# A change to a kernel

A Trainium2 kernel in Tile. Each change is traced through the code before it is run; then its result is given, and at the end why.

## The inputs

From the reference program:

~~~python
D_MODEL = 1024
BATCH = 1
SEQ = 256
DEPTH = 2
GRID_W = 64
CTX_LEN = 256
CHUNK = 128
EPS = 1e-6
ROPE_THETA = 10000.0
N_MOD = 9
A_WIDTH = D_MODEL // 2
A_GROUPS = 8
A_GROUP_DIM = A_WIDTH // A_GROUPS
ATT_HEADS = 8
ATT_KV_HEADS = 2
ATT_GROUP = ATT_HEADS // ATT_KV_HEADS
ATT_HEAD_DIM = (D_MODEL // 2) // ATT_HEADS
ATT_Q = ATT_HEADS * ATT_HEAD_DIM
ATT_KV = ATT_KV_HEADS * ATT_HEAD_DIM
EVEN_IN = 2 * A_WIDTH + ATT_Q + 2 * ATT_KV
EVEN_CAT = A_WIDTH + ATT_Q
ML_HEADS = 8
ML_QK_DIM = (D_MODEL // 2) // ML_HEADS
ML_V_DIM = D_MODEL // ML_HEADS
ML_QK = ML_HEADS * ML_QK_DIM
ML_V = ML_HEADS * ML_V_DIM
CONV_WIDTH = 3
ODD_IN = 2 * ML_QK + 2 * ML_V + 4 * ML_HEADS
FFN_HIDDEN = ((8 * D_MODEL // 3 + 127) // 128) * 128
N_EVEN = (DEPTH + 1) // 2
N_ODD = DEPTH // 2
kernel_name = "hybrid_gmlp_gqa_mlstm_dit_trunk"
_drawn_inputs = setup_inputs
def setup_inputs(seed: int = 0) -> dict:
    key = jax.random.key(seed)
    ks = jax.random.split(key, 24)
    def nrm(k, shape, scale=1.0):
        return jax.random.normal(k, shape, jnp.float32) * scale
    d, f = D_MODEL, FFN_HIDDEN
    gi = nrm(ks[18], (N_ODD, 2, ML_HEADS), 0.1)
    gf = jnp.linspace(3.0, 6.0, ML_HEADS, dtype=jnp.float32) + nrm(ks[19], (N_ODD, 2, ML_HEADS), 0.1)
    ml_gate_b = jnp.stack([gi[:, 0], gf[:, 0], gi[:, 1], gf[:, 1]], axis=1).reshape(N_ODD, 4 * ML_HEADS)
    return {
        "x": nrm(ks[0], (BATCH, SEQ, d)),
        "c": nrm(ks[1], (BATCH, d)),
        "ctx": nrm(ks[2], (BATCH, CTX_LEN, d)),
        "c_ctx": nrm(ks[3], (d,)),
        "mod_w": nrm(ks[4], (DEPTH, d, N_MOD * d), 0.5 * d ** -0.5),
        "mod_b": nrm(ks[5], (DEPTH, N_MOD * d), 0.1),
        "norm_g": 1.0 + nrm(ks[6], (DEPTH, 3, d), 0.1),
        "ffn_w13": nrm(ks[7], (DEPTH, 2, d, 2 * f), d ** -0.5),
        "ffn_w2": nrm(ks[8], (DEPTH, 2, f, d), f ** -0.5),
        "ab_w_in": nrm(ks[9], (N_EVEN, d, EVEN_IN), d ** -0.5),
        "ab_gate_norm_g": 1.0 + nrm(ks[10], (N_EVEN, A_WIDTH), 0.1),
        "ab_spatial_w": nrm(ks[11], (N_EVEN, A_GROUPS, CHUNK, CHUNK), CHUNK ** -0.5),
        "ab_spatial_b": 1.0 + nrm(ks[12], (N_EVEN, A_GROUPS, CHUNK), 0.1),
        "ab_q_norm_g": 1.0 + nrm(ks[13], (N_EVEN, ATT_HEAD_DIM), 0.1),
        "ab_k_norm_g": 1.0 + nrm(ks[14], (N_EVEN, ATT_HEAD_DIM), 0.1),
        "ab_w_out": nrm(ks[15], (N_EVEN, EVEN_CAT, d), EVEN_CAT ** -0.5),
        "ml_w_in": nrm(ks[16], (N_ODD, d, ODD_IN), d ** -0.5),
        "ml_conv_w": nrm(ks[17], (N_ODD, CONV_WIDTH, 2 * ML_QK), CONV_WIDTH ** -0.5),
        "ml_gate_b": ml_gate_b,
        "ml_out_norm_g": 1.0 + nrm(ks[20], (N_ODD, ML_V), 0.1),
        "ml_w_out": nrm(ks[21], (N_ODD, ML_V, d), ML_V ** -0.5),
        "final_norm_g": 1.0 + nrm(ks[22], (d,), 0.1),
    }
def setup_inputs(seed=0):
    import zlib
    import numpy as np
    out = dict(_drawn_inputs(seed))
    spreads = {}
    factors = {'ab_gate_norm_g': 3.298,
     'ab_spatial_b': 3.44,
     'ab_q_norm_g': 8.0,
     'ab_k_norm_g': 8.0,
     'ml_out_norm_g': 3.347}
    for name, (base, spread) in spreads.items():
        noise = np.random.default_rng([zlib.crc32(name.encode()), seed]).standard_normal(out[name].shape)
        drawn = base * np.exp(spread * noise) if base else spread * noise
        out[name] = jnp.asarray(drawn.astype(out[name].dtype))
    for name, factor in factors.items():
        out[name] = (out[name] * factor).astype(out[name].dtype)
    return out
~~~

## The kernel

This version passes the check below. Parts that the changes do not touch are left out, as marked.

~~~python
from contextlib import ExitStack
import concourse.bass as bass
import concourse.tile as tile
from concourse import mybir
from concourse.masks import make_identity
from concourse._compat import with_exitstack
F32 = mybir.dt.float32
F32R = mybir.dt.float32r
AF = mybir.ActivationFunctionType
ALU = mybir.AluOpType
AX = mybir.AxisListType
PSUM = bass.MemoryType.PSUM
P = 128
D = 1024
KD = D // P
T = 512
HT = 256
FH = 2816
KF = FH // P
EPS = 1e-6
HD = 64
LEAD = 60
FINK = 15
RAWPOKES = (8, 16)
OGS = {6: 2, 7: 2, 8: 2, 9: 0}
OGN = 1
POKES = (1, 3)
# ... lines 28 to 55 left out
):
# ... lines 57 to 61 left out
    const = ctx.enter_context(tc.tile_pool(name="const", bufs=1))
    zp = ctx.enter_context(tc.tile_pool(name="zp", bufs=1))
    rawp = ctx.enter_context(tc.tile_pool(name="rawp", bufs=4))
    whp = ctx.enter_context(tc.tile_pool(name="whp", bufs=4))
    tmp = ctx.enter_context(tc.tile_pool(name="tmp", bufs=2))
    mm = ctx.enter_context(tc.tile_pool(name="mm", bufs=4, space=PSUM))
    aux = ctx.enter_context(tc.tile_pool(name="aux", bufs=4, space=PSUM))
    def bank(name="ps"):
        return mm.tile([P, 512], F32, tag="mm", name=name)
    def abank(name="pa"):
        return aux.tile([P, 512], F32, tag="aux", name=name)
    def wraw(src, k0, nk, c0, ncol, p=None):
        raw = (p or rawp).tile([P, 2048], F32, tag="raw", name="raw", bufs=7 if p else 4)
        v = raw[:, : nk * ncol].rearrange("p (k c) -> p k c", c=ncol)
        nc.sync.dma_start(
            out=v,
            in_=src[k0 * P : (k0 + nk) * P, c0 : c0 + ncol].rearrange("(k p) c -> p k c", p=P),
        )
        return v
    def wsplit(view, a, b):
        hi_t = whp.tile([P, 1024], F32R, tag="whi", name="whi")
        lo_t = whp.tile([P, 1024], F32R, tag="wlo", name="wlo")
        hi = hi_t[:, : a * b].rearrange("p (a b) -> p a b", b=b)
        lo = lo_t[:, : a * b].rearrange("p (a b) -> p a b", b=b)
        act.copy(hi, view)
        dve.tensor_tensor(lo, view, hi.bitcast(F32), op=ALU.subtract)
        return hi, lo
    def mm3(ps, ah, al, bh, bl, start, stop):
        pe.matmul(ps, ah, bh, start=start, stop=False)
        pe.matmul(ps, ah, bl, start=False, stop=False)
        pe.matmul(ps, al, bh, start=False, stop=stop)
    def tr(out_ps, in_sb, n=P):
        pe.transpose(out_ps, in_sb, ident[:n, :n])
    def rstd_of(dst, src, scale):
        n = dst.shape[-1]
        dve.tensor_scalar(dst, src, scale, EPS, op0=ALU.mult, op1=ALU.add)
        pool.tensor_tensor(dst, dst, mhalf[: dst.shape[0], :n], op=ALU.pow)
    ident = const.tile([P, P], F32, name="ident")
    make_identity(nc, ident)
    ones = const.tile([P, P], F32, name="ones")
    dve.memset(ones, 1.0)
    mhalf = const.tile([P, 16], F32, name="mhalf")
    dve.memset(mhalf, -0.5)
    xstack = ctx.enter_context(ExitStack())
    xin = xstack.enter_context(tc.tile_pool(name="xin", bufs=4))
    xts = []
    for t in range(4):
        src = x[0] if t < 2 else cx[0]
        xt = xin.tile([P, D], F32, tag="xt", name="xt")
        nc.sync.dma_start(out=xt, in_=src[(t % 2) * P : (t % 2 + 1) * P, :])
        xts.append(xt)
    rows = tmp.tile([100, P], F32, tag="rows", name="rows", bufs=1)
# ... lines 114 to 118 left out
    nc.sync.dma_start(out=rows[96:100], in_=gate_g[0].rearrange("(r p) -> r p", p=P))
    cols_ps = abank("cols_ps")
    tr(cols_ps[:, :100], rows, 100)
    cols = const.tile([P, 100], F32, name="cols")
    dve.tensor_copy(cols, cols_ps[:, :100])
    s_st = const.tile([P, KD, 32], F32, name="s_st")
# ... lines 125 to 131 left out
    modb = const.tile([P, 2, 72], F32, name="modb")
    for l in range(2):
        br = xin.tile([72, P], F32, tag="brows", name="brows", bufs=2)
        nc.sync.dma_start(out=br, in_=mod_b[l].rearrange("(r p) -> r p", p=P))
        bp = abank("modb_ps")
        tr(bp[:, :72], br, 72)
        dve.tensor_copy(modb[:, l], bp[:, :72])
    modT = [const.tile([P, 72, 2], F32, name=f"modT{l}") for l in range(2)]
    def mod_load(l, r, p=None):
        return wraw(mod_w[l], 0, KD, r * 256, 256, p)
    def mod_round(l, r, raw):
        ps = abank("mod_ps")
        for i in range(4):
            for j in range(4):
# ... lines 146 to 154 left out
        sb = tmp.tile([P, P], F32, tag="mod_sb", name="mod_sb", bufs=1)
        act.copy(sb, ps[:, :P])
        pt = abank("modT_ps")
        tr(pt[:, :P], sb)
        part = tmp.tile([P, 2, 2], F32, tag="mod_part", name="mod_part")
        pv = pt[:, :P].rearrange("p (k b c) -> p k b c", k=2, b=2)[:, :, :, 0:2]
        bb = modb[:, l, 2 * r : 2 * r + 2].unsqueeze(2).to_broadcast([P, 2, 2])
        dve.tensor_tensor(part, pv[:, 0], bb, op=ALU.add)
        dve.tensor_tensor(modT[l][:, 2 * r : 2 * r + 2, :], pv[:, 1], part, op=ALU.add)
    filler = []
    current = [None]
    turn = [None]
    hidp = [None]
    def mod_round_dve(l, r, hp):
        acc = hp.tile([P, 2, 512], F32, tag="mod_acc", name="mod_acc", bufs=1)
        for kh in range(2):
            raw = wraw(mod_w[l], 4 * kh, 4, r * 512, 512)
            for k in range(4):
                for v in range(2):
                    s1 = s_st[:, 4 * kh + k, v : v + 1]
                    if kh == 0 and k == 0:
                        dve.tensor_scalar(acc[:, v], raw[:, k], s1, None, op0=ALU.mult)
                    else:
                        dve.scalar_tensor_tensor(acc[:, v], raw[:, k], s1, acc[:, v], op0=ALU.mult, op1=ALU.add)
                yield
        ps = abank("mod_ps")
        for j in range(4):
            v, hf = j // 2, j % 2
            pe.matmul(
                ps[32 * j : 32 * (j + 1), :256],
                ones[:, 0:32],
                acc[:, v, hf * 256 : (hf + 1) * 256],
                start=True,
                stop=True,
                tile_position=(0, 32 * j),
            )
        sb = tmp.tile([P, T], F32, tag="sil", name="mod_sb2", bufs=3)
        act.copy(sb[:, :256], ps[:, :256])
        pt = abank("modT_ps")
        for b in range(2):
            tr(pt[:, b * P : (b + 1) * P], sb[:, b * P : (b + 1) * P])
        dve.tensor_tensor(
            modT[l][:, 4 * r : 4 * r + 4, :].rearrange("p (h b) v -> p h b v", h=2),
            pt[:, :256].rearrange("p (b v h c) -> p h b v c", b=2, v=2, h=2)[:, :, :, :, 0],
            modb[:, l, 4 * r : 4 * r + 4].rearrange("p (h b) -> p h b", h=2).unsqueeze(3).to_broadcast([P, 2, 2, 2]),
            op=ALU.add,
        )
    def fill(n=1, more=True):
        for _ in range(n):
            while True:
                if current[0] is None:
                    if not filler:
                        return
                    turn[0] = filler.pop(0)
                    current[0] = mod_round_dve(*turn[0], hidp[0])
                with tc.high_priority(offset=LEAD):
                    done = next(current[0], "end") == "end"
                if done:
                    current[0] = None
                    if n == 1 and not more:
                        return
                    continue
                break
    def mvec(l, v):
        while current[0] is not None or filler:
            nxt_round = turn[0] if current[0] is not None else filler[0]
            if nxt_round > (l, v * 2 + 1):
                break
            fill(1)
        return modT[l][:, v * 8 : (v + 1) * 8, :]
    def new_z(n=T):
        return tuple(zp.tile([P, KD, T + 2], F32R, tag=tag, name=tag)[:, :, :n] for tag in ("zhi", "zlo"))
    def stats_from(acc, half):
        part, last = acc["sum"], acc["last"][half]
        st = abank("st_ps")
        for t in range(2):
            c0 = half * HT + t * P
            pe.matmul(st[:, t : t + 1], part[:, c0 : c0 + P], ones[:, 0:1], start=True, stop=False)
            pe.matmul(st[:, t : t + 1], last[:, t * P : (t + 1) * P], ones[:, 0:1], start=False, stop=True)
        return st[:, 0:2]
    pend = []
    def poke():
        if pend:
            pend.pop(0)()
    def settle():
        while pend:
            poke()
    def rstd(ssq):
        rs = tmp.tile([P, 2], F32, tag="rs", name="rs")
        rstd_of(rs, ssq, 1.0 / D)
        return rs
    def spread(rs):
        bc = abank("bc_ps")
        for t in range(2):
            dg = tmp.tile([P, P], F32, tag="diag", name="diag")
            dve.tensor_scalar(dg, ident, rs[:, t : t + 1], None, op0=ALU.mult)
            pe.matmul(bc[:, t * P : (t + 1) * P], ones, dg, start=True, stop=True)
        return bc
    def norm_z(l, i, half, bc, A, ks, z):
        B = mvec(l, 3 * i)
        sl = slice(half * HT, (half + 1) * HT)
        for k in ks:
            t = tmp.tile([P, HT], F32, tag="nt", name="nt", bufs=3)
# ... lines 258 to 261 left out
            dve.scalar_tensor_tensor(
# ... lines 263 to 265 left out
                z[0][:, k, sl].bitcast(F32),
                op0=ALU.add,
                op1=ALU.subtract,
            )
    def norm_A(A, l, i, ks):
        n = ks.stop - ks.start
        dve.scalar_tensor_tensor(
            A[:, ks],
            mvec(l, 3 * i + 1)[:, ks],
            1.0,
            ng[:, l, i, ks].unsqueeze(2).to_broadcast([P, n, 2]),
            op0=ALU.add,
            op1=ALU.mult,
        )
    def new_A(l, i):
        A = tmp.tile([P, KD, 2], F32, tag="normA", name="normA")
        norm_A(A, l, i, slice(0, KD))
        return A
    def resid(acc, d, ps, c0, n, gate):
        for half in range(2):
            a, b = max(c0, half * HT), min(c0 + n, (half + 1) * HT)
            if a >= b:
                continue
            dve.scalar_tensor_tensor(
                hT[:, d, a:b],
                ps[:, a - c0 : b - c0],
                gate[:, d, half : half + 1],
                hT[:, d, a:b],
                op0=ALU.mult,
                op1=ALU.add,
            )
        part = acc["sum"]
        if d == 0:
            act.activation(part[:, c0 : c0 + n], hT[:, d, c0 : c0 + n], AF.Square)
        elif d < KD - 1:
            sq = tmp.tile([P, T], F32, tag="sil", name="sq", bufs=3)
            act.activation(sq[:, :n], hT[:, d, c0 : c0 + n], AF.Square)
            dve.tensor_tensor(part[:, c0 : c0 + n], part[:, c0 : c0 + n], sq[:, :n], op=ALU.add)
        else:
            sq = tmp.tile([P, HT], F32, tag="sil", name="sqlast", bufs=3)
            act.activation(sq[:, :n], hT[:, d, c0 : c0 + n], AF.Square)
            acc["last"][c0 // HT] = sq
    def new_acc():
        return {"sum": tmp.tile([P, T], F32, tag="acc", name="acc", bufs=1), "last": {}}
    class Next:
        def __init__(self, l, i, halves=2):
            self.l, self.i, self.halves = l, i, halves
            self.z = None
        def prep(self):
            if self.z is None:
                self.z = new_z(T if self.halves == 2 else T + 2)
                self.A = new_A(self.l, self.i)
        def feature(self, d):
            if self.halves == 2:
                return
            if self.z is None:
                self.prep()
                B = mvec(self.l, 3 * self.i)[:, :, 0:1].to_broadcast([P, KD, 2])
# ... lines 324 to 327 left out
            t = tmp.tile([P, HT], F32, tag="nt", name="nt", bufs=3)
# ... lines 329 to 331 left out
        def half(self, acc, half):
# ... lines 333 to 336 left out
            def stats():
                got["rs"] = rstd(stats_from(acc, half))
            def scale():
                bc = spread(got["rs"])
                if self.halves == 1:
                    self.bc = hidp[0].tile([P, HT], F32, name="bcs")
                    act.copy(self.bc, bc[:, :HT])
                norm_z(self.l, self.i, half, bc, self.A, range(KD), self.z)
            pend.extend([stats, scale])
    class Final:
        def __init__(self):
            self.hg = None
            self.ps = {}
        def feature(self, d):
            if self.hg is None:
                self.hg = zp.tile([P, KD, T + 2], F32, tag="zhi", name="hg")
                self.ot = zp.tile([P, KD, T + 2], F32, tag="zlo", name="ot")
            dve.tensor_scalar(self.hg[:, d, :HT], hT[:, d, :HT], fing[:, d : d + 1], None, op0=ALU.mult)
        def turn(self, hf):
            for t in range(2):
                pt = abank("out_ps")
                for j in range(4):
                    tr(pt[:, j * P : (j + 1) * P], self.hg[:, hf * 4 + j, t * P : (t + 1) * P])
                self.ps[hf, t] = pt
        def finish(self, acc):
            rs = rstd(stats_from(acc, 0))
            self.turn(1)
            for hf in range(2):
                for t in range(2):
                    o = self.ot[:, hf * 2 + t, :512]
                    if t == 0:
                        act.activation(o, self.ps[hf, t], AF.Copy, scale=rs[:, t : t + 1])
                    else:
                        dve.tensor_scalar(o, self.ps[hf, t], rs[:, t : t + 1], None, op0=ALU.mult)
                    nc.sync.dma_start(out=out[0, t * P : (t + 1) * P, hf * 512 : (hf + 1) * 512], in_=o)
    def ffn(l, i, z, N, parts, nxt, fill13=0, fill2=0, first=None, raw=None, final=None):
        acc = new_acc()
        nf = [0.0]
        def tick(n):
            nf[0] += n
            while nf[0] >= 1.0:
                nf[0] -= 1.0
                fill(1)
        with tc.tile_pool(name=f"hid{l}{i}", bufs=1) as hp:
            hidp[0] = hp
            hh = hp.tile([P, KF, N], F32R, name="hh")
            hl = hp.tile([P, KF, N], F32R, name="hl")
            def hidden(f, pg, pu):
                sil = tmp.tile([P, T], F32, tag="sil", name="sil", bufs=3)
                act.activation(sil[:, :N], pg[:, :N], AF.Silu)
                dve.tensor_tensor(sil[:, :N], sil[:, :N], pu[:, :N], op=ALU.mult)
                act.copy(hh[:, f], sil[:, :N])
                dve.tensor_tensor(hl[:, f], sil[:, :N], hh[:, f].bitcast(F32), op=ALU.subtract)
            def hidden_raw(f, pg, pu):
                col = hp.tile([P, 2], F32, tag="col", name="col", bufs=2)
                gu = hp.tile([P, 2, HT], F32, tag="gu", name="gu", bufs=2)
                for n, ps in enumerate((pg, pu)):
                    dve.tensor_copy(col[:, n : n + 1], ps[:, HT : HT + 1])
                    dve.tensor_tensor(gu[:, n], ps[:, :HT], raw.bc, op=ALU.mult)
                sil = tmp.tile([P, T], F32, tag="sil", name="sil", bufs=3)
                act.activation(sil[:, :HT], gu[:, 0], AF.Silu, bias=col[:, 0:1])
                dve.scalar_tensor_tensor(sil[:, :HT], gu[:, 1], col[:, 1:2], sil[:, :HT], op0=ALU.add, op1=ALU.mult)
                act.copy(hh[:, f], sil[:, :HT])
                dve.tensor_tensor(hl[:, f], sil[:, :HT], hh[:, f].bitcast(F32), op=ALU.subtract)
            for cc in range(KF // 2):
                if cc == 0 and first is not None:
                    for j in range(2):
                        hidden(j, first[0][2 * j], first[0][2 * j + 1])
                    continue
                if cc == 1 and first is not None:
                    rg, ru = first[1]
                    hidden(2, first[0][4], first[0][5])
                else:
                    rg = wraw(w13[l, i], 0, KD, cc * 256, 256)
                    ru = wraw(w13[l, i], 0, KD, FH + cc * 256, 256)
                if cc == 0:
                    ws = [wsplit(r[:, :, j * P : (j + 1) * P], KD, P) for j in range(2) for r in (rg, ru)]
                    pss = [bank() for _ in range(4)]
                    if raw is not None:
                        order = [(a, k) for k in range(6) for a in (0, 1)]
                        order += [(a, k) for a in (0, 1) for k in (6, 7)]
# ... lines 418 to 428 left out
                    for n, (c0, c1) in enumerate(parts):
# ... lines 430 to 434 left out
                        for a, k in order:
                            if a == 0 and k in POKES:
                                poke()
                            mm3(
# ... lines 439 to 443 left out
                else:
                    for j in range(2):
                        if cc == 1 and j == 0 and first is not None:
                            continue
                        pss = []
                        for r in (rg, ru):
                            wh, wl = wsplit(r[:, :, j * P : (j + 1) * P], KD, P)
                            ps = abank("ps") if raw is not None and cc == 1 else bank()
                            for k in range(KD):
                                mm3(ps[:, :N], wh[:, k], wl[:, k], z[0][:, k, :N], z[1][:, k, :N], k == 0, k == KD - 1)
                            pss.append(ps)
                        hidden(cc * 2 + j, *pss)
                        tick(fill13)
            gate = tmp.tile([P, KD, 2], F32, tag="gate", name="gate")
            dve.tensor_scalar(gate, mvec(l, 2 + 6 * i), 0.5, None, op0=ALU.mult)
            for dp in range(KD // 2):
                last = dp == KD // 2 - 1
                for half, (c0, c1) in enumerate([(0, HT), (HT, T)] if last and N == T else [(0, N)]):
                    pss = [bank() for _ in range(2)]
                    for k0, nk in ((0, 8), (8, 7), (15, 7)):
                        if final is not None and last and k0 == FINK:
                            final.turn(0)
                        r = wraw(w2[l, i], k0, nk, dp * 256, 256)
                        for j in range(2):
                            wh, wl = wsplit(r[:, :, j * P : (j + 1) * P], nk, P)
                            for k in range(nk):
                                kk = k0 + k
                                if half == 1 and j == 0 and kk in (2, 6):
                                    poke()
                                mm3(
                                    pss[j][:, c0:c1], wh[:, k], wl[:, k],
                                    hh[:, kk, c0:c1], hl[:, kk, c0:c1], kk == 0, kk == KF - 1,
                                )
                        if not last:
                            tick(fill2)
                        elif half == 0 and k0 == 0:
                            while current[0] is not None:
                                fill(1, more=False)
                    for j in range(2):
                        resid(acc, dp * 2 + j, pss[j][:, c0:c1], c0, c1 - c0, gate)
                        if final is not None:
                            final.feature(dp * 2 + j)
                    if last and nxt is not None:
                        nxt.half(acc, half)
            if final is not None:
                final.finish(acc)
    def fm_weights(src, c0):
        r = wraw(src, 0, KD, c0, 256)
        return [wsplit(r[:, :, j * P : (j + 1) * P], KD, P) for j in range(2)]
    def fm_body(ws, z, N, consume, between=None):
        for j in range(2):
            wh, wl = ws[j]
            ps = bank()
            for k in range(KD):
                mm3(ps[:, :N], wh[:, k], wl[:, k], z[0][:, k, :N], z[1][:, k, :N], k == 0, k == KD - 1)
                if k == 3 and N == T:
                    yield
                if k == 3 and between is not None:
                    between()
            consume(j, ps[:, :N])
            yield
    def tm_weights(src, c0):
        r = wraw(src, 0, KD, c0, 256)
        return [wsplit(r[:, 4 * s : 4 * s + 4, :], 4, 256) for s in range(2)]
    def tm_tile(ws, t, z, consume, between=None):
        ps = bank()
        o = ps[:, :256]
        sl = slice(t * P, (t + 1) * P)
        for k in range(KD):
            wh, wl = ws[k // 4]
            if between is not None and k == 4:
                between()
            zh, zl = z[0][:, k, sl], z[1][:, k, sl]
# ... lines 517 to 520 left out
    def tm_body(ws, z, consume):
        for t in range(4):
            tm_tile(ws, t, z, consume)
            yield
    def stream(chunks):
        ws = chunks[0][0]()
        for n, (_, body) in enumerate(chunks):
            here = ws
            if n + 1 < len(chunks):
                ws = chunks[n + 1][0]()
            yield from body(here)
    def out_proj(load, korder, zh, zl, N, gate, nxt):
        acc = new_acc()
        for q in range(2):
# ... lines 535 to 538 left out
            for half, (c0, c1) in enumerate([(0, HT), (HT, T)] if N == T else [(0, N)]):
                pss = {}
                ko = (6 if N == T else 6) if q == 0 and half == 0 else 0
                def step(a, k):
                    if a not in pss:
                        pss[a] = (bank if a < 2 or N < T or ko == 0 else abank)()[:, : c1 - c0]
                    mm3(
                        pss[a], ws[a][0][:, k], ws[a][1][:, k],
                        zh[:, k, c0:c1], zl[:, k, c0:c1], k == korder[0], k == korder[-1],
                    )
# ... lines 549 to 555 left out
                for a in range(4):
                    for kn, k in enumerate(korder[ko:]):
                        if half == 1 and a == 0 and kn in (2, 6):
                            poke()
                        step(a, k)
                    resid(acc, q * 4 + a, pss[a], c0, c1 - c0, gate)
                    if q == 1:
                        for d in (a, 4 + a):
                            nxt.feature(d)
                if q == 1:
                    nxt.half(acc, half)
    def even_mixer(l, z, em, nxt):
        W = ab_w_in[0]
        rt = em.tile([P, 2, 2, HD], F32, name="rt")
        nc.sync.dma_start(out=rt, in_=rope_t.rearrange("(t p) a d -> p t a d", p=P))
        gb = em.tile([P, 2, HD], F32, name="gb")
        nc.sync.dma_start(out=gb[:, 0, :], in_=q_g[0].partition_broadcast(P))
        nc.sync.dma_start(out=gb[:, 1, :], in_=k_g[0].partition_broadcast(P))
        tabC = em.tile([P, 2, 2, HD], F32, name="tabC")
        tabS = em.tile([P, 2, 2, HD], F32, name="tabS")
# ... lines 576 to 583 left out
        kst = em.tile([P, 2, 2, T], F32R, name="kst")
        qst = {}
        lo64, hi64 = slice(0, 64), slice(64, 128)
        va = em.tile([P, 4, P], F32, name="va")
        cath = em.tile([P, KD, T], F32R, name="cath")
        catl = em.tile([P, KD, T], F32R, name="catl")
        qs = [em.tile([P, 512], F32, tag="qs", name=f"qs{t}", bufs=4) for t in range(4)]
        rsq = em.tile([P, 4, 8], F32, name="rsq")
        def ssq_rstd(ps, nh, dst, scale):
            n = nh * HD
            sq = em.tile([P, 256], F32, tag="qsq", name="qsq", bufs=2)
            act.activation(sq[:, :n], ps, AF.Square)
            dve.tensor_reduce(dst, sq[:, :n].rearrange("p (h d) -> p h d", d=HD), axis=AX.X, op=ALU.add)
            k = 1.0 / (scale * scale)
            dve.tensor_scalar(dst, dst, k / HD, k * EPS, op0=ALU.mult, op1=ALU.add)
            pool.tensor_tensor(dst, dst, mhalf[:, :nh], op=ALU.pow)
        def rope_g(t, ps, nh, which, dst):
# ... lines 601 to 605 left out
            s3 = tmp.tile([P, HT], F32, tag="nt", name="qs3", bufs=3)
# ... lines 607 to 618 left out
        def use_q(w):
            def f(t, ps):
                rope_g(t, ps, 4, 0, qs[t].rearrange("p (i w d) -> p i w d", w=2, d=HD)[:, :, w])
                ssq_rstd(ps, 4, rsq[:, t, 4 * w : 4 * w + 4], 0.125)
            return f
        def q_transpose(t):
            qst[t] = em.tile([P, 4, 2, P], F32R, tag="qst", name="qst", bufs=2)
            pt = abank("qT_ps")
            for p in range(4):
                tr(pt[:, p * P : (p + 1) * P], qs[t][:, p * P : (p + 1) * P])
            p3 = pt.rearrange("p (j t) -> p j t", j=4)
            for w in range(2):
                own, other = (lo64, hi64) if w == 0 else (hi64, lo64)
                act.copy(qst[t][own, :, w], p3[own])
                dve.tensor_tensor(qst[t][other, :, w], p3[own], qst[t][own, :, w].bitcast(F32), op=ALU.subtract)
        def k_transpose(t):
            pt = abank("kT_ps")
            for w in range(2):
                tr(pt[:, w * P : (w + 1) * P], kss[t][:, w * P : (w + 1) * P])
            sl = slice(t * P, (t + 1) * P)
            p3 = pt[:, : 2 * P].rearrange("p (w t) -> p w t", w=2)
            act.copy(kst[:, :, 0, sl], p3)
            dve.tensor_tensor(kst[:, :, 1, sl], p3, kst[:, :, 0, sl].bitcast(F32), op=ALU.subtract)
        def use_kv(t, ps):
            act.copy(va[:, t], ps[:, P : 2 * P])
            ks = em.tile([P, 2 * P], F32, tag="ks", name="ks", bufs=3)
            kt = tmp.tile([P, HT], F32, tag="nt", name="kt", bufs=3)[:, :P]
            rs = em.tile([P, 8], F32, tag="qrs", name="krs", bufs=3)
# ... lines 647 to 677 left out
        bbc = em.tile([P, 4, P], F32, name="bbc")
# ... lines 679 to 683 left out
        wsT = em.tile([P, 8, P], F32, name="wsT")
        for g2 in range(2):
            wr = tmp.tile([P, T], F32, tag="sil", name="wr", bufs=3).rearrange("p (g s) -> p g s", g=4)
# ... lines 687 to 691 left out
        vn = [em.tile([P, 512], F32, tag="qs", name=f"vn{t}", bufs=4) for t in range(4)]
        us = {}
        def gelu2(dst, ps, n):
            w = tmp.tile([P, T], F32, tag="sil", name="gl", bufs=3)[:, :n]
            act.activation(w, ps, AF.Square)
            pool.tensor_scalar(w, w, 0.044715, 1.0, op0=ALU.mult, op1=ALU.add)
            dve.tensor_tensor(w, w, ps, op=ALU.mult)
            act.activation(w, w, AF.Tanh, scale=0.7978845608028654)
            dve.scalar_tensor_tensor(dst, w, 1.0, ps, op0=ALU.add, op1=ALU.mult)
        def use_v(cv):
            def f(t, ps):
                vt = em.tile([P, 256], F32, tag="vt", name="vt", bufs=2)
                gelu2(vt, ps, 256)
                sq = em.tile([P, 256], F32, tag="qsq", name="vsq", bufs=2)
                act.activation(sq, vt, AF.Square)
                rs = em.tile([P, 8], F32, tag="qrs", name="vrs", bufs=3)
# ... lines 708 to 717 left out
        def gate_pair(i):
# ... lines 719 to 729 left out
            at = tmp.tile([P, T], F32, tag="sil", name="at", bufs=3)
# ... lines 731 to 741 left out
        def v_part(cv):
            return (lambda: tm_weights(W, 512 + cv * 256)) if cv else (lambda: wv0), lambda ws: tm_body(ws, z, use_v(cv))
        def u_part(cv):
            us[cv] = em.tile([P, 2, T], F32, tag="u", name="u", bufs=1)
            def use_u(j, ps):
                gelu2(us[cv][:, j], ps, T)
                gate_pair(2 * cv + j)
            return (lambda: fm_weights(W, cv * 256)), lambda ws: fm_body(ws, z, T, use_u)
        def gmlp():
            return stream([v_part(0), u_part(0), v_part(1), u_part(1)])
        units = [(t, p) for t in range(4) for p in range(4)]
        st = {}
        def keys(t):
            return (0, 4) if t < 2 else (2, 2)
        def att_score(n):
# ... lines 757 to 771 left out
            mx = em.tile([P, 2], F32, tag="mx", name="mx", bufs=3)
            sm = em.tile([P, 2], F32, tag="sm", name="sm", bufs=3)
            prs = []
            for w in range(2):
# ... lines 776 to 778 left out
                pr = em.tile([P, 512], F32, tag="pr", name="pr", bufs=4)
# ... lines 780 to 787 left out
        def att_transpose(n):
            t, p = units[n]
            nkt = keys(t)[1]
            nk = nkt * P
            for w in range(2):
                pt = bank("prT_ps")
                for kt in range(nkt):
                    tr(pt[:, kt * P : (kt + 1) * P], st[n][w][:, kt * P : (kt + 1) * P])
                pT = em.tile([P, 512], F32, tag="pT", name="pT", bufs=3)
                act.copy(pT[:, :nk], pt[:, :nk])
                st[n][w] = pT
# ... lines 799 to 826 left out
        def wout(dp):
            raw = rawp.tile([P, 2048], F32, tag="raw", name="raw")
            v = raw.rearrange("p (k c) -> p k c", c=256)
            cs = slice(dp * 256, (dp + 1) * 256)
            nc.sync.dma_start(out=v[:, 0:4], in_=ab_w_out[0, 0:512, cs].rearrange("(k p) c -> p k c", p=P))
            for w in range(2):
                nc.sync.dma_start(
                    out=v[64 * w : 64 * w + 64, 4:8],
                    in_=ab_w_out[0, 512 + 256 * w : 768 + 256 * w, cs].rearrange("(k p) c -> p k c", p=64),
                )
            return v
# ... lines 838 to 852 left out
    def odd_mixer(l, z, om, nxt):
        W = ml_w_in[0]
        VW = ML_V + 2
        def conv_silu(j, ps, N, dst):
            y = om.tile([P, T], F32, tag="gt", name="cy", bufs=7)
            act.activation(y[:, :N], ps, AF.Copy, scale=convw[:, 1, j : j + 1])
            y3 = y[:, :N].rearrange("p (s t) -> p s t", t=HT)
            p3 = ps.rearrange("p (s t) -> p s t", t=HT)
            dve.scalar_tensor_tensor(
                y3[:, :, 1:HT], p3[:, :, 0 : HT - 1], convw[:, 0, j : j + 1], y3[:, :, 1:HT], op0=ALU.mult, op1=ALU.add
            )
            dve.scalar_tensor_tensor(
                y3[:, :, 0 : HT - 1], p3[:, :, 1:HT], convw[:, 2, j : j + 1], y3[:, :, 0 : HT - 1], op0=ALU.mult, op1=ALU.add
            )
            act.activation(dst, y[:, :N], AF.Silu)
        qT = om.tile([P, 4, HT], F32, name="qT")
# ... lines 869 to 874 left out
        gw = rawp.tile([P, 2048], F32, tag="raw", name="gw")
        gwv = gw[:, :1024].rearrange("p (k c) -> p k c", c=P)
        pool.memset(gwv, 0.0)
        gbias = om.tile([P, 1], F32, name="gbias")
        pool.memset(gbias, 0.0)
        for gi, r0 in ((0, 0), (2, 32), (1, 64), (3, 96)):
# ... lines 881 to 891 left out
        G = om.tile([P, T], F32, tag="gt", name="G", bufs=7)
        act.activation(G, gps, AF.Identity, bias=gbias)
        selp = om.tile([P, 2, 8, 64], F32R, name="selp")
        selh = om.tile([P, 64], F32R, name="selh")
# ... lines 896 to 901 left out
        mask = om.tile([P, 2, P], F32, name="mask")
# ... lines 903 to 906 left out
        ab = om.tile([P, T], F32, tag="gt", name="ab", bufs=7)
        dve.scalar_tensor_tensor(ab[fr], G[fr], -1.0, G[fr], op0=ALU.mult, op1=ALU.max)
        act.activation(ab[fr], ab[fr], AF.Exp, scale=-1.0)
        uu = om.tile([P, T], F32, tag="gt", name="uu", bufs=7)
        dve.tensor_scalar(uu[fr], ab[fr], 1.0, None, op0=ALU.add)
        ln = om.tile([P, T], F32, tag="gt", name="ln", bufs=7)
# ... lines 913 to 916 left out
        LI = om.tile([64, T], F32, tag="gt", name="LI", bufs=7)
        LF = om.tile([64, T], F32, tag="gt", name="LF", bufs=7)
        def reorder(dst, src, rd, rs):
            for s in range(2):
                o = dst[rd : rd + 32, s * HT : (s + 1) * HT]
                a, b = (1 - s) * HT, (2 - s) * HT
                if rd % 64 == 0:
                    dve.tensor_copy(o, src[rs : rs + 32, a:b])
                else:
                    dve.tensor_copy(o, src[rs : rs + 32, a:b][:, ::-1])
# ... lines 927 to 930 left out
        bcum = om.tile([64, T], F32, tag="gt", name="bcum", bufs=7)
# ... lines 932 to 936 left out
        M = om.tile([64, T], F32, tag="gt", name="M", bufs=7)
        mst = om.tile([64, 4], F32, name="mst")
# ... lines 939 to 947 left out
        NM = om.tile([64, T], F32, tag="gt", name="NM", bufs=7)
        dve.tensor_scalar(NM, M, -1.0, None, op0=ALU.mult)
        aN = om.tile([64, 2], F32, name="aN")
        ep = om.tile([64, T], F32, tag="gt", name="ep", bufs=7)
        aj = om.tile([64, HT], F32, name="aj")
# ... lines 953 to 960 left out
        fl = om.tile([64, HT], F32, name="fl")
        dve.tensor_tensor(fl, NM[:, HT:T], bcum[:, HT:T], op=ALU.subtract)
        act.activation(fl, fl, AF.Exp)
        pk = om.tile([P, T], F32, tag="gt", name="pk", bufs=7)
# ... lines 965 to 968 left out
        pkl = om.tile([64, 3, HT], F32, name="pkl")
# ... lines 970 to 972 left out
        nms = om.tile([P, 2, HT], F32R, name="nms")
        act.copy(nms[0:64], pkl[:, 1:3])
        dve.tensor_tensor(nms[64:128], pkl[:, 1:3], nms[0:64].bitcast(F32), op=ALU.subtract)
        def sel(d, p):
            return selp[:, d, 2 * p : 2 * p + 2, :].rearrange("r h c -> r (h c)")
        tokc = om.tile([P, 4, P], F32, name="tokc")
        tokf = om.tile([P, 2, 64], F32, name="tokf")
        adec = om.tile([P, 8, 2], F32, name="adec")
        ogT = om.tile([P, 8], F32, name="ogT")
        og = tmp.tile([8, P], F32, tag="rows", name="og", bufs=1)
# ... lines 983 to 999 left out
        kT = om.tile([P, 4, T], F32, name="kT")
        def k_part(ck):
            return (lambda: fm_weights(W, 512 + ck * 256)), lambda ws: fm_body(
                ws, z, T, lambda j, ps: conv_silu(4 + ck * 2 + j, ps, T, kT[:, ck * 2 + j])
            )
        vs, sgs = {}, {}
        def v_part(p):
            def body(ws):
                vs[p] = om.tile([P, 4, 2, VW], F32, tag="v", name="v", bufs=2)
                pool.memset(vs[p][:, :, :, ML_V:VW], 1.0)
                return tm_body(
                    ws, z, lambda t, ps: act.copy(vs[p][:, t, :, 0:ML_V], ps.rearrange("p (h e) -> p h e", e=ML_V))
                )
            return (lambda: tm_weights(W, 1024 + p * 256)), body
        def o_part(p):
            def body(ws):
                sgs[p] = om.tile([P, 2, HT], F32, tag="sg", name="sg", bufs=4)
                def use_o(j, ps):
                    act.activation(sgs[p][:, j], ps, AF.Sigmoid)
                    dve.tensor_scalar(sgs[p][:, j], sgs[p][:, j], ogT[:, 2 * p + j : 2 * p + j + 1], None, op0=ALU.mult)
                return fm_body(ws, z, HT, use_o)
            return (lambda: fm_weights(W, 2048 + p * 256)), body
        def kvo():
            return stream([k_part(0), k_part(1), v_part(0)] + [o_part(p) for p in range(4)] + [v_part(p) for p in range(1, 4)])
        seq = ((2, 3, 0), (3, 2, 1))
        Cs, qas = {}, {}
        def states(p):
# ... lines 1027 to 1029 left out
            ek = om.tile([P, 6, P], F32, tag="ek", name="ek", bufs=2)
# ... lines 1031 to 1040 left out
            C = om.tile([P, 2, 2, VW], F32, tag="Cst", name="Cst", bufs=2)
# ... lines 1042 to 1064 left out
            qas[p] = om.tile([P, 2, HT], F32, tag="qa", name="qa", bufs=2)
# ... lines 1066 to 1073 left out
        rh = om.tile([P, 8, HT], F32R, name="rh")
        rl = om.tile([P, 8, HT], F32R, name="rl")
        wts, hss = {}, {}
        def weights(h):
# ... lines 1078 to 1092 left out
            wt = om.tile([P, 512], F32, tag="gt", name="wt", bufs=7)
# ... lines 1094 to 1105 left out
        def combine(h):
            p, w = h // 2, h % 2
            hp = slice(64 * w, 64 * w + 64)
            hs = om.tile([P, 2, ML_V], F32, tag="hs", name="hs", bufs=3)
            ss = om.tile([P, 2], F32, tag="ss", name="ss", bufs=3)
            for t in range(2):
# ... lines 1112 to 1121 left out
                dn = om.tile([P, 2], F32, tag="dn", name="dn", bufs=4)
# ... lines 1123 to 1128 left out
                sq = om.tile([P, ML_V], F32, tag="osq", name="osq", bufs=1)
# ... lines 1130 to 1134 left out
        def readout(h):
            pt = abank("hT_ps")
            for t in range(2):
                tr(pt[:, t * P : (t + 1) * P], hss[h][:, t])
            rr = om.tile([P, HT], F32, tag="gt", name="rr", bufs=7)
            dve.tensor_tensor(rr, pt[:, :HT], sgs[h // 2][:, h % 2], op=ALU.mult)
            act.copy(rh[:, h], rr)
            dve.tensor_tensor(rl[:, h], rr, rh[:, h].bitcast(F32), op=ALU.subtract)
        g = kvo()
        def run(n):
            for _ in range(n):
                next(g, None)
# ... lines 1147 to 1152 left out
        run(4)
        og_ = out_proj(lambda dp: wraw(ml_w_out[0], 0, KD, dp * 256, 256), list(range(KD)), rh, rl, HT, mvec(l, 5), nxt)
        for h in range(8):
            if h < 7 and h % 2 == 0:
                weights(h + 1)
            run(1)
            if h < 6:
                run(1)
            if h % 2 == 1 and h < 7:
                states(h // 2 + 1)
                weights(h + 1)
            combine(h)
            for _ in range(OGS.get(h, 0)):
                next(og_)
            if h > 0:
                readout(h - 1)
        for _ in range(OGS[8]):
            next(og_)
        readout(7)
        for _ in range(OGS[9]):
            next(og_)
        for _ in og_:
            pass
    hT = const.tile([P, KD, T], F32, name="hT")
    stat = const.tile([P, 4], F32, name="stat")
    pre = [(v * 4 + g) for g in range(4) for v in (1, 0)]
    raws = {}
    for t in range(4):
        xt = xts[t]
        sq = xin.tile([P, D], F32, tag="raw", name="sq", bufs=7)
# ... lines 1183 to 1193 left out
    A = tmp.tile([P, KD, 2], F32, tag="normA", name="normA")
    bcs = []
    for half in range(2):
        b = xin.tile([P, HT], F32, tag="bc", name="bc", bufs=2)
# ... lines 1198 to 1201 left out
    wraws = [rawp.tile([P, 2048], F32, tag="raw", name="raw0", bufs=4).rearrange("p (k c) -> p k c", c=256) for _ in wcol]
    first = [bank() for _ in range(4)] + [abank() for _ in range(2)]
    wsp = []
    for a in range(6):
        wp, nb = (whp, 4) if a < 4 else (xin, 2)
        wsp.append(
            [
                wp.tile([P, 1024], F32R, tag=tg, name=tg, bufs=nb).rearrange("p (k c) -> p k c", c=P)
# ... lines 1210 to 1212 left out
    def load_w(i, ks, cs):
        nc.sync.dma_start(
            out=wraws[i][:, ks, cs],
            in_=w13[0, 0][ks.start * P : ks.stop * P, wcol[i] + cs.start : wcol[i] + cs.stop].rearrange("(k p) c -> p k c", p=P),
        )
    def step(a, k):
        mm3(first[a], wsp[a][0][:, k], wsp[a][1][:, k], z[0][:, k], z[1][:, k], k == 0, k == KD - 1)
    def mod_part(g):
        mods = [(v * 4 + g, mod_load(0, v * 4 + g, xin)) for v in (1, 0)]
        ks = slice(2 * g, 2 * g + 2)
        for i in range(4):
            load_w(i, ks, slice(0, P if i >= 2 else 256))
        for r, raw in mods:
            mod_round(0, r, raw)
# ... lines 1227 to 1241 left out
    for i in (2, 3):
        load_w(i, slice(0, KD), slice(P, 256))
    first = (first, wraws[2:])
    xstack.close()
    HALVES = [(0, HT), (HT, T)]
    filler.extend([(0, r) for r in range(4, 18)] + [(1, r) for r in range(18)])
    nxt = Next(0, 1)
    ffn(0, 0, z, T, [(0, T)], nxt, fill13=3.5, fill2=4, first=first)
    z = nxt.z
    nxt = Next(0, 2)
    with tc.tile_pool(name="em", bufs=1) as em:
        even_mixer(0, z, em, nxt)
    z = nxt.z
    nxt = Next(1, 0)
    ffn(0, 1, z, T, HALVES, nxt, fill13=3, fill2=3.5)
    z = nxt.z
    nxt = Next(1, 1)
    ffn(1, 0, z, T, HALVES, nxt, fill13=3, fill2=3.5)
    z = nxt.z
    nxt = Next(1, 2, 1)
    with tc.tile_pool(name="om", bufs=1) as om:
        odd_mixer(1, z, om, nxt)
    ffn(1, 1, nxt.z, HT, [(0, HT)], None, raw=nxt, final=Final())
ML_V = 128
def _rope_tables():
    import numpy as np
    axis = HD // 2
    inv = (10000.0 ** (-np.arange(0, axis, 2, dtype=np.float32) / np.float32(axis))).astype(np.float32)
    tok = np.arange(HT)
    row, col = (tok // 64).astype(np.float32), (tok % 64).astype(np.float32)
    ar, ac = row[:, None] * inv, col[:, None] * inv
    tab = np.zeros((HT, 2, HD), np.float32)
    tab[:, 0] = np.concatenate([np.cos(ar), np.cos(ar), np.cos(ac), np.cos(ac)], axis=1)
    tab[:, 1] = np.concatenate([-np.sin(ar), np.sin(ar), -np.sin(ac), np.sin(ac)], axis=1)
    return tab
_INS = [
# ... lines 1278 to 1281 left out
_OUTS = [((1, 256, 1024), "float32")]
def kernel(**inputs):
# ... lines 1284 to 1292 left out
    for name, a in vals.items():
        arrays[f"in_{name}_dram"] = a
        args.append(nc.dram_tensor(f"in_{name}_dram", a.shape, _mybir.dt.from_np(a.dtype), kind="ExternalInput").ap())
    for i, (shape, dtype) in enumerate(_OUTS):
        dt = _mybir.dt.from_np(_np.dtype(dtype))
        args.append(nc.dram_tensor(f"out_{i}_dram", shape, dt, kind="ExternalOutput").ap())
# ... lines 1299 to 1303 left out
~~~

## The check

Each version is built for the chip and then run in the instruction-level simulator with its race detector on. The run must end, and the outputs must be finite and agree with the reference within bounds. A version can fail by a data race, a semaphore race, a deadlock, NaN or inf, wrong values, a read of memory that it has not written, or a refusal by the build. The simulator fills memory that was never written with NaN and refuses most reads of bytes that still belong to an earlier tile. Tile gives a tile its slot at its first write; tiles of one tag take their slots in the order in which the code first writes them, while other ready work may be reordered; a deadlock over slots is found when the kernel is built.

## Change 1, to the kernel above

~~~diff
--- before.py
+++ after.py
@@ -20,6 +20,8 @@
 EPS = 1e-6
 HD = 64
 LEAD = 60
+GROUPS = (((4, 6), (6, 10), (10, 18)), ((0, 4), (4, 6), (6, 18)))
+MAXG = 12
 FINK = 15
 RAWPOKES = (8, 16)
 OGS = {6: 2, 7: 2, 8: 2, 9: 0}
@@ -100,6 +102,9 @@
     make_identity(nc, ident)
     ones = const.tile([P, P], F32, name="ones")
     dve.memset(ones, 1.0)
+    onehot = const.tile([P, MAXG + 31], F32, name="onehot")
+    dve.memset(onehot, 0.0)
+    dve.memset(onehot[:, MAXG - 1 : MAXG], 1.0)
     mhalf = const.tile([P, 16], F32, name="mhalf")
     dve.memset(mhalf, -0.5)
     xstack = ctx.enter_context(ExitStack())
@@ -162,6 +167,7 @@
         dve.tensor_tensor(part, pv[:, 0], bb, op=ALU.add)
         dve.tensor_tensor(modT[l][:, 2 * r : 2 * r + 2, :], pv[:, 1], part, op=ALU.add)
     filler = []
+    group = {}
     current = [None]
     turn = [None]
     hidp = [None]
@@ -177,28 +183,36 @@
                     else:
                         dve.scalar_tensor_tensor(acc[:, v], raw[:, k], s1, acc[:, v], op0=ALU.mult, op1=ALU.add)
                 yield
-        ps = abank("mod_ps")
+        r0, n = next((a, b - a) for a, b in GROUPS[l] if a <= r < b)
+        m = r - r0
+        if m == 0:
+            group["ps"] = abank("mod_ps")
+        ps = group["ps"]
         for j in range(4):
             v, hf = j // 2, j % 2
             pe.matmul(
                 ps[32 * j : 32 * (j + 1), :256],
-                ones[:, 0:32],
+                onehot[:, MAXG - 1 - m : MAXG + 31 - m],
                 acc[:, v, hf * 256 : (hf + 1) * 256],
-                start=True,
-                stop=True,
+                start=(m == 0),
+                stop=(m == n - 1),
                 tile_position=(0, 32 * j),
             )
+        if m < n - 1:
+            return
         sb = tmp.tile([P, T], F32, tag="sil", name="mod_sb2", bufs=3)
         act.copy(sb[:, :256], ps[:, :256])
         pt = abank("modT_ps")
         for b in range(2):
             tr(pt[:, b * P : (b + 1) * P], sb[:, b * P : (b + 1) * P])
-        dve.tensor_tensor(
-            modT[l][:, 4 * r : 4 * r + 4, :].rearrange("p (h b) v -> p h b v", h=2),
-            pt[:, :256].rearrange("p (b v h c) -> p h b v c", b=2, v=2, h=2)[:, :, :, :, 0],
-            modb[:, l, 4 * r : 4 * r + 4].rearrange("p (h b) -> p h b", h=2).unsqueeze(3).to_broadcast([P, 2, 2, 2]),
-            op=ALU.add,
-        )
+        for v in range(2):
+            o = slice(4 * r0, 4 * (r0 + n))
+            dve.tensor_tensor(
+                modT[l][:, o, v].rearrange("p (i h b) -> p i h b", h=2, b=2),
+                pt[:, :256].rearrange("p (b v h i) -> p v i h b", b=2, v=2, h=2)[:, v, :n],
+                modb[:, l, o].rearrange("p (i h b) -> p i h b", h=2, b=2),
+                op=ALU.add,
+            )
     def fill(n=1, more=True):
         for _ in range(n):
             while True:
~~~

### Trace

1. The hunks, in diff order.
   - Constants: `GROUPS` gives per layer the ranges of 512-column rounds that share a bank, and `MAXG = 12`.
   - `const` gains `onehot`, [128, 43] fp32, zero except column 11.
   - `group = {}` carries a PSUM tile between generator calls.
   - In `mod_round_dve`, the `mod_ps` bank (tag `aux`, 4 slots) is taken only at `m == 0`. Matmuls accumulate with `start=(m == 0)`. Rounds below `n - 1` return early.
   - The evacuation into `modT[l]` is now two adds per group, over blocks `4*r0` to `4*(r0+n)`.

2. `onehot`: can a window leave the tile? For m = 0 the window is 11:43, and for m = 11 it is 0:32. Both are 32 wide inside 43. The 1 in column 11 falls on window column m. Two DVE memsets write it before any reader, and Tile orders the overlap between them. It costs 172 bytes per partition, a small growth. Closed.

3. Accumulation: does one `start` wipe another column tile? j = 0..3 write partitions 32j to 32j+31, one quadrant each. The Trainium skill's PSUM page states that a first matmul clears bits over the bank times only the quadrants written. At m = 0 each j clears its own quadrant. At m = 1 each j adds its column sums on row m and zeros on the other 31. No other matmul targets this tile while it is held. A full group of 12 fills rows 0..11, and rows 12..31 are written with zeros. The operands are fp32 from SBUF and the output is fp32 in PSUM. Legal.

4. Evacuation indices: is the permutation right? Row = 32*(2v+h)+i. After `tr`, `pt` column = b*128 + 64v + 32h + i, which matches `(b v h i)` with i of 32. The view `p v i h b`, cut at `[:, v, :n]`, is [128, n, 2, 2]. The destination block is 4*(r0+i)+2h+b. The old code put half h, block b at 4r+2h+b, the same place. `modb` uses the same order. The only PSUM input is `pt`, since `modb` is SBUF. Each call writes all 4n blocks for one v. The values are right once the call happens.

5. When does it happen? Old: each round wrote its own four blocks. New: blocks `4*r0` onward are written only after round r0+n-1. The guard is unchanged: `if nxt_round > (l, v * 2 + 1): break`. It waits for the rounds of vector v, not for the end of that vector's group. So whether some vector is read between its own rounds and its group's end must be counted.

6. Cost of a round. The `yield` sits inside `for k in range(4)`, at the level of `for v`, so a round has 2 × 4 = 8 yields. `fill(1)` consumes one yield; if it meets the end it runs the tail and goes on to the next round's first yield. With `filler` starting at (0,4), fill number f is in round 4 + floor((f-1)/8).

7. Fills in `ffn(0, 0, ..., fill13=3.5, fill2=4, first=first)`. cc = 0 takes `continue` with no tick. At cc = 1, j = 0 continues and j = 1 ticks. cc = 2..10 ticks twice each, 18 times. That is 19 ticks, 66.5, so 66 fills. Rounds 4..11 are finished and round 12 is in progress.
   - `mvec(0, 2)` for the gate: `turn` is (0,12) > (0,5), so it breaks. Group (4,6) was evacuated at the end of round 5. Safe.
   - In the second phase, dp = 0, 1, 2 tick three times each with 4: 36 more fills, 102 in all. Fill 102 is in round 4 + floor(101/8) = 16, its sixth yield.
   - dp = 3, half 0, k0 = 0 runs `fill(1, more=False)` until `current[0]` is None. That finishes round 16 and returns without starting round 17.
   The omitted FFN lines 418 to 434 lie in the `cc == 0` branch that `first` skips.

8. State after the first FFN: groups (4,6) and (6,10) are evacuated. Round 16 has m = 6 in the group with r0 = 10, n = 8, so `if m < n - 1: return` is taken. Round 17 still waits at the head of `filler`. Thus `modT[0][:, 40:72]` has no writer so far. `mvec(0, 3)` and `mvec(0, 4)` for `Next(0, 1)` read blocks 24:40, written after round 9. Safe.

9. Who reads blocks 40:72 next? `even_mixer(0, z, em, nxt)` runs with `nxt = Next(0, 2)`. Its `prep` calls `new_A(0, 2)`, hence `mvec(l, 3 * i + 1)` = `mvec(0, 7)`. There `current[0]` is None and `filler[0]` is (0,17), while the bound is (0,15). (0,17) > (0,15), so it breaks at once and returns blocks 56:64, unwritten. `norm_z` asks for `mvec(0, 6)`, bound (0,13), with the same break, blocks 48:56. The mixer gate (v = 5 in the printed odd mixer; the even call is left out) has bound (0,11) and would break too.

10. Could an unseen line of `even_mixer` run round 17 first? Such a fill would take `mod_acc` from `hidp[0]`, the `hid00` pool whose `with` block has ended; no printed line sets another during the mixer. The bodies of `half` and `out_proj` are partly left out and not guessed at. The first printed call able to run round 17 is `mvec(0, 8)` in `ffn(0, 1)`, or its ticks, both after the mixer's `norm_z` work is recorded. Tile's dependencies follow trace order, so a later write cannot feed those earlier reads. The old per-round evacuation had written blocks 40:68 by this point; removing it removed that writer.

11. Layer 1: 19 rounds remain. `ffn(0, 1)` gives at least 60 + 31 = 91 fills and drains its twelfth round, (1,10). (0,4) is complete for `Next(1, 0)`. `ffn(1, 0)` has 7 rounds left, 56 yields, with 20 × 3 = 60 fills in its first phase, so (6,18) ends before `Next(1, 1)`. Sound there.

12. Slots: the open `mod_ps` tile keeps one of four `aux` banks through the mixer, leaving three. `q_transpose`, `spread` and `step` use abanks that are drained in turn; `att_score` is partly unseen, so no deadlock is claimed.

13. Ranking: the certain fault is the read of `modT[0]` blocks 56:64 and 48:56 (likely 40:48 earlier) one round before the group's evacuation. This memory has never been written and holds the simulator's NaN fill. The expected first failure is a read of unwritten memory; NaN in the output would be its consequence. The slot pressure is only possible.

Verdict before the run: it reads memory that it has not written, or goes out of bounds (chance of passing: 6 in 100).

### Result

The version read memory that it had not written, or went out of bounds.

~~~text
RuntimeError: Attempt to read data for sbuf tensor modT0_125 (id: 20) accessed memory that's uninitialized
~~~

## Trying a fix

Steps 8 and 9 found it: the uninitialized sbuf tensor `modT0_125` is `modT[0]`, whose blocks 40:72 await round 17. The repair must evacuate rounds 10 to 16 within the first FFN. Ending that group at 17 needs no closed `hidp[0]` pool and leaves no bank open.

~~~diff
--- before.py
+++ after.py
@@ -21,5 +21,5 @@
 HD = 64
 LEAD = 60
-GROUPS = (((4, 6), (6, 10), (10, 18)), ((0, 4), (4, 6), (6, 18)))
+GROUPS = (((4, 6), (6, 10), (10, 17), (17, 18)), ((0, 4), (4, 6), (6, 18)))
 MAXG = 12
 FINK = 15
~~~

The first FFN makes 102 fills and then drains round 16, so blocks 40:68 are written before the mixer reads 40:64. Round 17 alone writes 68:72 in `ffn(0, 1)`, before `mvec(0, 8)` is used. No `mod_ps` bank spans the mixer. Its group has n = 1, so start and stop are both true. The risk left is the bank of group (6, 18), open from `ffn(0, 1)` into `ffn(1, 0)`, and any left-out tick; it looks small. Chance of passing: 85 in 100.

The patched version passed the check.

The run confirms that closing the group after round 16 removes the uninitialized read, and no fault it hid appeared. It does not show which read failed, and the patched version was not run on a chip. The fix text's "must evacuate rounds 10 to 16" is too strong: the mixer's reads of 40:64 need rounds 10 to 15 only, and round 16 is included so that no group's bank is left open over the mixer. The forecast's reads of 40:48 rest on left-out lines. The patch cures the fault and keeps the batching, giving up one shared evacuation. The guard in `mvec` still ignores group ends and could be mended too.

## Why change 1 failed

The rule comes from the code: the guard in `mvec` waits for a vector's own rounds, while the data appears at its group's end. A reader is safe when the count of fills has carried the work past that end. Before the change each round wrote its own blocks, so the two moments were the same.

A chip (not run) would use stale bytes as modulation, since no write precedes the read.

The trace in hindsight. Steps 6 to 9 decided it, and their counts hold. Step 11 also recounts: 91 fills reach (1,10), and the 56 yields left fit within 60 fills.

The result settles that no unseen line wrote the blocks before the read that failed, which step 10 left open. It does not show which read came first. Step 9's mixer gate, for v = 5, rested on left-out lines.

Step 12's held `aux` bank was only a possible second concern. The patched version does not have it during the mixer, because its group ends with the drained round and the next has not begun. The run of change 1 shows that it did not block: a deadlock over slots is found when the kernel is built, and that version got as far as the simulator's read error.

To carry over. When per-item write-backs are batched into one per group, check each guard that waits for an item against the group's last member, and count where the background work stands at each reader.
